# A change to a kernel

A Trainium2 kernel in raw Bass for eight cores. Each change is traced through the code before it is run; then its result is given, and at the end why.

## The inputs

From the reference program:

~~~python
D_MODEL = 1024
BATCH = 1
SEQ = 1024
DEPTH = 1
CHUNK = 64
PLE_DIM = 256
RET_HEADS = 4
RET_QK_DIM = 64
RET_V_DIM = 128
RET_ROT_BASE = 10000.0
ATT_Q_HEADS = 8
ATT_KV_HEADS = 2
ATT_HEAD_DIM = 64
WINDOW = 128
WINDOW_CHUNKS = WINDOW // CHUNK
ROPE_THETA = 500000.0
ROPE_DIM = ATT_HEAD_DIM // 4
D_FF = 2816
CONV_WIDTH = 3
LN_EPS = 1e-5
RMS_EPS = 1e-6
NEG_INF = -1e30
ALPHA = (2.0 * DEPTH) ** 0.25
BETA = (8.0 * DEPTH) ** -0.25
RET_Q_W = RET_HEADS * RET_QK_DIM
RET_V_W = RET_HEADS * RET_V_DIM
ATT_Q_W = ATT_Q_HEADS * ATT_HEAD_DIM
ATT_KV_W = ATT_KV_HEADS * ATT_HEAD_DIM
IN_WIDTHS = (RET_Q_W, RET_Q_W, RET_V_W, RET_V_W, ATT_Q_W, ATT_KV_W, ATT_KV_W)
IN_SCALES = (1.0, 1.0, BETA, 1.0, 1.0, 1.0, BETA)
IN_SPLITS = tuple(int(s) for s in np.cumsum(IN_WIDTHS)[:-1])
IN_COLS = sum(IN_WIDTHS)
MIX_WIDTH = RET_V_W + ATT_Q_W
kernel_name = "hybrid_retention_swa_sink_layer"
_drawn_inputs = setup_inputs
def setup_inputs(seed: int = 0) -> dict:
    key = jax.random.key(seed)
    ks = jax.random.split(key, 16)
    def nrm(k, shape, scale):
        return jax.random.normal(k, shape, jnp.float32) * scale
    x = nrm(ks[0], (BATCH, SEQ, D_MODEL), 1.0)
    p = nrm(ks[1], (DEPTH, BATCH, SEQ, PLE_DIM), 1.0)
    positions = (jax.random.randint(ks[2], (BATCH, 1), 0, 4096, jnp.int32)
                 + jnp.arange(SEQ, dtype=jnp.int32)[None, :])
    col_scale = jnp.concatenate([jnp.full((w,), s, jnp.float32) for w, s in zip(IN_WIDTHS, IN_SCALES)])
    w_in = nrm(ks[3], (DEPTH, D_MODEL, IN_COLS), D_MODEL ** -0.5) * col_scale
    w_out = nrm(ks[4], (DEPTH, MIX_WIDTH, D_MODEL), MIX_WIDTH ** -0.5 * BETA)
    attn_sinks = nrm(ks[5], (DEPTH, ATT_Q_HEADS), 0.5)
    ln1_g = 1.0 + nrm(ks[6], (DEPTH, D_MODEL), 0.02)
    ln1_b = nrm(ks[7], (DEPTH, D_MODEL), 0.02)
    w_up = nrm(ks[8], (DEPTH, D_MODEL, 2 * D_FF), D_MODEL ** -0.5)
    conv_w = nrm(ks[9], (DEPTH, CONV_WIDTH, 2 * D_FF), CONV_WIDTH ** -0.5)
    conv_b = nrm(ks[10], (DEPTH, 2 * D_FF), 0.02)
    w_down = nrm(ks[11], (DEPTH, D_FF, D_MODEL), D_FF ** -0.5 * BETA)
    ln2_g = 1.0 + nrm(ks[12], (DEPTH, D_MODEL), 0.02)
    ln2_b = nrm(ks[13], (DEPTH, D_MODEL), 0.02)
    w_ple_gate = nrm(ks[14], (DEPTH, D_MODEL, D_MODEL), D_MODEL ** -0.5)
    w_ple_proj = nrm(ks[15], (DEPTH, PLE_DIM, D_MODEL), PLE_DIM ** -0.5)
    return {"x": x, "p": p, "positions": positions, "w_in": w_in, "w_out": w_out,
            "attn_sinks": attn_sinks, "ln1_g": ln1_g, "ln1_b": ln1_b, "w_up": w_up,
            "conv_w": conv_w, "conv_b": conv_b, "w_down": w_down, "ln2_g": ln2_g,
            "ln2_b": ln2_b, "w_ple_gate": w_ple_gate, "w_ple_proj": w_ple_proj}
def setup_inputs(seed=0):
    import zlib
    import numpy as np
    out = dict(_drawn_inputs(seed))
    spreads = {}
    factors = {'attn_sinks': 8.0,
     'ln1_g': 2.9,
     'ln1_b': 3.079,
     'conv_b': 7.234,
     'ln2_g': 3.214,
     'ln2_b': 3.055}
    for name, (base, spread) in spreads.items():
        noise = np.random.default_rng([zlib.crc32(name.encode()), seed]).standard_normal(out[name].shape)
        drawn = base * np.exp(spread * noise) if base else spread * noise
        out[name] = __import__('jax').numpy.asarray(drawn.astype(out[name].dtype))
    for name, factor in factors.items():
        out[name] = (out[name] * factor).astype(out[name].dtype)
    return out
~~~

## The kernel

This version passes the check below. Parts that the changes do not touch are left out, as marked.

~~~python
import itertools
import numpy as np
import concourse.bass as bass
from concourse import mybir
from contextlib import ExitStack
P = 128
CORES = 8
TOKENS = 1024
MODEL = 1024
NK = MODEL // P
CHUNK = 64
RET_HEADS, RET_QK, RET_V = 4, 64, 128
PAIRS = RET_HEADS // 2
Q_HEADS, KV_HEADS, HEAD = 8, 2, 64
GROUP = Q_HEADS // KV_HEADS
FF = 2816
NF = FF // P
ROPE_DIM = HEAD // 4
HALF_R, HALF_A = RET_QK // 2, ROPE_DIM // 2
ALPHA = 2.0 ** 0.25
LN_EPS, RMS_EPS = 1e-5, 1e-6
HALO = 2
QW = P + HALO
WIN = 2 * P
Q0 = WIN - QW
PRE_T = TOKENS // P - 2
W = 512
MASKED = -1e30
WARM_UP = 8
ANGLE_MAGIC = 1.5 * 2.0 ** 23
TWO_PI = (6.28125, 1.9340515136718750e-3, 1.2551362e-6)
PI_BELOW = 3.1415925
A_PERM_R, A_PERM_A = 0, P
A_FREQ_R, A_FREQ_A = 2 * P, 2 * P + 1
A_FREQ_PRE = 2 * P + 2
A_END = A_FREQ_PRE + HALF_R
B_QDEC = 0
B_KDEC = B_QDEC + PAIRS * QW
B_KDEC_PRE = B_KDEC + RET_HEADS
B_SDEC = B_KDEC_PRE + PRE_T * RET_HEADS
B_IDENT = B_SDEC + PAIRS
B_DECAY = B_IDENT + P
B_DECAY_H = B_DECAY + RET_HEADS * P
B_END = B_DECAY_H + RET_HEADS * HALO
C_PREV_MASK, C_HALO_KEEP = 0, 1
S_SINK, S_SINK_H, S_LN1 = 2, 6, 8
S_END = S_LN1 + 2 * NK
UNIT = 2048
SLOTS = 14
PREVIOUS = ["xT0", "xT1", "xT2", "x0", "x1", "x2"]
OTHERS = ["xw", "rk_hi", "x0_hi", "x1_hi", "x2_hi", "kx"]
GATES = 4
UNITS = ["rk", "xw", "rk_hi", "akv", "rq", "aq0", "aq1", "rg0", "rg1", "rv0", "rv1", "xT0", "xT1", "xT2", "x0", "x0_hi",
         "x1", "x1_hi", "x2", "x2_hi", "ple", "kx", "out0", "out1", "out2", "out3"]
LEAD = ["rk", "akv"]
LEAD_CUTS = {"rk": (0, 1, 2, 4, 6, NK), "xw": (0, 1, 2, 4, 6, NK), "akv": (0, 2, 4, 6, NK)}
SLOT = {"akv": 0, "rq": 1, "aq0": 2, "aq1": 3, "rg0": 4, "rg1": 5, "xT0": 6, "xT1": 7, "rk": 8, "rv0": 9, "rv1": 10,
        "rk_hi": 11, "xw": 12, "xT2": 13, "x0": 0, "x1": 1, "x2": 2, "x0_hi": 3, "x1_hi": 4, "x2_hi": 5, "kx": 6, "ple": 7,
        "out0": 8, "out1": 11, "out2": 13, "out3": 3}
TURNS = [4, 5, 1, 2, 0, 6, 9, 10, 8, 11]
GATE_HI = [12, 7, 13, 3]
# ... lines 62 to 64 left out
GATE_PARTS = 4
GATE_FROM = 4
# ... lines 67 to 74 left out
SHARED = [u for u in UNITS if u not in PREVIOUS + OTHERS + LEAD]
def build(nc, lead, xw, x_units, w_units, cst_a_in, cst_q_in, cst_b_in, small_in, pos_in, conv_in, ln2, pT_in, out):
    fp32, f32r = mybir.dt.float32, mybir.dt.float32r
    ALU, ACT, AX = mybir.AluOpType, mybir.ActivationFunctionType, mybir.AxisListType
    ctx = ExitStack()
    with ctx:
        offsets = {}
        place = {"next": nc.sbuf_base + (-nc.sbuf_base) % 64}
        def sb(name, shape, dt=fp32):
            t = nc.alloc_sbuf_tensor_at(name, [P] + list(shape), dt, offset=place["next"])
            offsets[t.name] = place["next"]
            size = 4 * int(np.prod(shape))
            place["next"] += size + (-size) % 32
            assert place["next"] <= nc.sbuf_top, name
            return t
        def over(name, first, shape, dt=fp32):
            return nc.alloc_sbuf_tensor_at(name, [P] + list(shape), dt, offset=offsets[first.name])
        def sem(name):
            return ctx.enter_context(nc.semaphore(name))
# ... lines 94 to 97 left out
        cst_a, cst_b = sb("cst_a", [A_END]), sb("cst_b", [B_END])
        small = sb("small", [S_END])
        conv = sb("conv", [NF, 8])
        ones_rms, ones_ln, alpha_ident = sb("ones_rms", [P]), sb("ones_ln", [P]), sb("alpha_ident", [P])
        minus_half, eps_rms, eps_ln = sb("minus_half", [1]), sb("eps_rms", [1]), sb("eps_ln", [1])
# ... lines 103 to 112 left out
        N_TRIG = 2 * WIN + PRE_T * HALF_R
# ... lines 114 to 116 left out
        rk_raw, rq_raw, aq_raw, ak_raw = (sb("rk_raw", [PAIRS, WIN]), sb("rq_raw", [PAIRS, QW]),
                                          sb("aq_raw", [GROUP, QW]), sb("ak_raw", [WIN]))
# ... lines 119 to 135 left out
        probs, probs_h = sb("probs", [2, 4, P]), sb("probs_h", [KV_HEADS, P])
        probsT, probsT_h = sb("probsT", [2, 4, P]), sb("probsT_h", [KV_HEADS, GROUP * HALO])
        stat = sb("stat", [3, 6, 4])
        y_sq, y_normed, y_rstd = sb("y_sq", [2, 2 * QW]), sb("y_normed", [2, 2 * QW]), sb("y_rstd", [2, 2 * QW])
        k_tables = over("k_tables", y_sq, [2, PRE_T, RET_HEADS, HALF_R])
        assert offsets[y_sq.name] + 4 * 2 * PRE_T * RET_HEADS * HALF_R <= place["next"]
        cos_k, sin_k = k_tables[:, 0, :, :, :], k_tables[:, 1, :, :, :]
        place["end"], place["next"] = place["next"], first_half
        conv_ab, g_ff = sb("conv_ab", [2, 2, P]), sb("g_ff", [2, P])
        g_hi, g_lo = sb("g_hi", [4, P], f32r), sb("g_lo", [4, P], f32r)
        down_hi, down_lo = sb("down_hi", [3, MODEL], f32r), sb("down_lo", [3, MODEL], f32r)
        gains = sb("gains", [2, MODEL])
        bn, mean = sb("bn", [2, 6]), sb("mean", [2])
        var2, rstd2 = sb("var2", [1]), sb("rstd2", [1])
# ... lines 150 to 155 left out
        ident = cst_b[:, B_IDENT:B_DECAY]
# ... lines 157 to 165 left out
        trig_r = (cos[:, 0:WIN], sin[:, 0:WIN])
        trig_a = (cos[:, WIN:2 * WIN], sin[:, WIN:2 * WIN])
        trig_pre = tuple(t[:, 2 * WIN:N_TRIG].rearrange("p (t f) -> p t f", t=PRE_T) for t in (cos, sin))
        banks = [ctx.enter_context(nc.psum_tensor(f"bank{j}", [P, W], fp32)) for j in range(8)]
        def bank(j):
            return banks[j][:, :]
        U_BANK, D_BANK, T_BANK, GATE_BANK = ((6, 7), (0, 2)), (3, 1), (6, 7), (0, 2, 3)
        OUT_BANK, GROUPS = (0, 7, 6), (slice(0, 3), slice(3, 6), slice(6, NK))
        PIECES = (slice(0, W), slice(W, W + W // 2), slice(W + W // 2, 2 * W))
        def before(u):
            return next((v for v in reversed(UNITS[:UNITS.index(u)]) if SLOT[v] == SLOT[u]), None)
        landed = {u: sum(SLOT[v] == SLOT[u] and v not in OTHERS + LEAD for v in UNITS[:n + 1])
                  for n, u in enumerate(UNITS)}
        def unit(u, shape, buffer=slots):
            t = buffer[SLOT[u]][:, :]
            return t.rearrange("p (a b) -> p a b", a=shape[0]) if len(shape) == 2 else \
                t.rearrange("p (a b c) -> p a b c", a=shape[0], b=shape[1])
        unit_in = [sem(f"unit_in{j}") for j in range(SLOTS)]
        lead_in = {u: [sem(f"{u}_in{j}") for j in range(len(c) - 1)] for u, c in LEAD_CUTS.items()}
        cst_a_s, cst_q_s, cst_b_s, pos_s, small_s, conv_s, pT_s, gains_s = (
            sem(n) for n in ("cst_a", "cst_q", "cst_b", "pos", "small", "conv", "pT", "gains"))
        out_s = sem("out")
        filled = sem("filled")
        angle_s, sine_s = sem("angle"), sem("sine")
        proj_rk, proj_ak, proj_rq, proj_aq, proj_v, proj_rg = (
            sem("proj_" + n) for n in ("rk", "ak", "rq", "aq", "v", "rg"))
        raw_rk, raw_ak, raw_rq, raw_aq = (sem("raw_" + n) for n in ("rk", "ak", "rq", "aq"))
        swap_rk, swap_ak, swap_rq, swap_aq = (sem("swap_" + n) for n in ("rk", "ak", "rq", "aq"))
        rot_rk, rot_ak, rot_rq, rot_aq = (sem("rot_" + n) for n in ("rk", "ak", "rq", "aq"))
        v_s, v_even_s, silu_s = sem("v"), sem("v_even"), sem("silu")
        rk_hi_s, rk_lo_s, xT_lo_s, x_lo_s, x_hi_s = (
            sem(n) for n in ("rk_hi", "rk_lo", "xT_lo", "x_lo", "x_hi"))
        pre_proj, pre_read, pre_rot, k_hi_s, k_lo_s = (sem(n) for n in ("pre_proj", "pre_read", "pre_rot", "k_hi", "k_lo"))
        kprev_T, kprev_s = sem("kprev_T"), sem("kprev")
        r_score, r_decayed = sem("r_score"), sem("r_decayed")
# ... lines 201 to 217 left out
        FILLS = 8
        GATE_TASKS = GATES * GATE_PARTS
        def gate_part(q):
            return q // GATE_PARTS, slice(q % GATE_PARTS * (UNIT // GATE_PARTS),
                                          (q % GATE_PARTS + 1) * (UNIT // GATE_PARTS))
        def wait_unit(engine, u):
            engine.wait_ge(unit_in[SLOT[u]], 16 * landed[u])
        def lead_tile(u, j):
            a, b = LEAD_CUTS[u][j:j + 2]
            return slots[SLOT[u]][:, a * WIN:b * WIN]
        def lead_part(u, j):
            a, b = LEAD_CUTS[u][j:j + 2]
            flat, at = (xw, 0) if u == "xw" else (lead, LEAD.index(u) * P * UNIT)
            return flat[at + a * P * WIN:at + b * P * WIN].rearrange("(p c) -> p c", p=P)
        def last_use(u):
            kind = u.rstrip("0123456789")
            j = int(u[len(kind):] or 0)
            return {"rk": (pre_proj, PRE_T), "rk_hi": (pre_proj, PRE_T), "xw": (l_x, 1),
                    "akv": (proj_v, 1), "rq": (proj_rq, 1), "aq": (proj_aq, j + 1), "rg": (proj_rg, j + 1),
                    "rv": (st_done, 1), "kx": (st_done, 1),
                    "xT": (pre_proj, 2 * j + 2),
                    "x": (kx_done, NK), "x0_hi": (kx_done, NK), "x1_hi": (kx_done, NK), "x2_hi": (kx_done, NK),
                    "out": (o_done, (1, 2, 2, 3)[j % 4]), "ple": (ple_done, 1),
                    "up": (u_done, 2 * j + 2), "down": (down_lo_s, 2 * j + 2)}[kind]
        block = ctx.enter_context(nc.Block())
        @block.sync
        def _(sp):
            def load(u):
                if before(u):
                    sp.wait_ge(*last_use(before(u)))
                src = x_units[PREVIOUS.index(u)] if u in PREVIOUS else w_units[SHARED.index(u)]
                sp.dma_start(slots[SLOT[u]][:, :], src).then_inc(unit_in[SLOT[u]], 16)
            for j in range(len(LEAD_CUTS["rk"]) - 1):
                sp.dma_start(lead_tile("rk", j), lead_part("rk", j)).then_inc(lead_in["rk"][j], 16)
                if j == 1:
                    sp.dma_start(posi[:, :], pos_in).then_inc(pos_s, 16)
                if j == 2:
                    sp.dma_start(cst_a[:, :], cst_a_in).then_inc(cst_a_s, 16)
            for j in (0, 2):
                sp.dma_start(lead_tile("akv", j), lead_part("akv", j)).then_inc(lead_in["akv"][j], 16)
            load("rq")
            sp.dma_start(cst_b[:, 0:B_IDENT], cst_q_in).then_inc(cst_q_s, 16)
            for u in ("aq0", "aq1", "rg0", "rg1"):
                load(u)
            sp.dma_start(small[:, :], small_in).then_inc(small_s, 16)
            sp.dma_start(cst_b[:, B_IDENT:B_END], cst_b_in).then_inc(cst_b_s, 16)
            for u in UNITS[UNITS.index("rv0"):UNITS.index("ple")]:
                if u not in OTHERS:
                    load(u)
            sp.dma_start(pT[:, :, :], pT_in).then_inc(pT_s, 16)
            sp.dma_start(conv[:, :, :], conv_in).then_inc(conv_s, 16)
            load("ple")
            for u in UNITS[UNITS.index("out0"):]:
                if u == f"up{NF // 2}":
                    sp.wait_ge(l_mean, 1)
                    sp.dma_start(gains[:, :, :], ln2).then_inc(gains_s, 16)
                load(u)
            for n, cols in enumerate(PIECES):
                sp.wait_ge(gt_add, n + 1)
                sp.dma_start(out[:, cols], o[:, cols]).then_inc(out_s, 16)
            sp.wait_ge(out_s, 16 * len(PIECES))
        @block.tensor
        def _(pe):
            mm = nc.tensor.matmul
            def three(dst, a_hi, a_lo, b_hi, b_lo, first, last):
                mm(dst, a_hi, b_hi, start=first, stop=False)
                mm(dst, a_hi, b_lo, start=False, stop=False)
                return mm(dst, a_lo, b_hi, start=False, stop=last)
            def columns(dst, w, x):
                for k in range(NK):
                    last = mm(dst, w(k), x(k), start=k == 0, stop=k == NK - 1)
                return last
            def tokens(dst, x, w):
                for k in range(NK):
                    last = mm(dst, x(k), w(k), start=k == 0, stop=k == NK - 1)
                return last
            def window(k):
                return xT[:, k, :]
            def queries(k):
                return xT[:, k, Q0:WIN]
            pe.wait_ge(filled, 1)
            for _ in range(WARM_UP):
                mm(bank(6)[:, 0:P], ones_rms[:, :], ones_rms[:, :], start=True, stop=True)
            def lead_piece(u, k):
                if k in LEAD_CUTS[u]:
                    pe.wait_ge(lead_in[u][LEAD_CUTS[u].index(k)], 16)
            rk_w, akv_w = unit("rk", (NK, 256)), unit("akv", (NK, 256))
            RK_BANK = (0, 7)
# ... lines 306 to 313 left out
            for k in range(NK):
# ... lines 315 to 318 left out
                for b in range(2):
                    last = mm(bank(2)[:, b * P:(b + 1) * P], xT[:, k, b * P:(b + 1) * P], akv_w[:, k, P:2 * P],
                              start=k == 0 and b == 0, stop=k == NK - 1 and b == 1, skip_group_check=True)
            last.then_inc(proj_v, 1)
            def project(u, dst, done, between=None):
                wait_unit(pe, u)
                w = unit(u, (NK, 256))
                for n in range(2):
                    last = columns(dst[:, n * QW:(n + 1) * QW], lambda k: w[:, k, n * P:(n + 1) * P], queries)
                    if n == 0 and between is not None:
                        between()
                last.then_inc(done, 1)
            pe.wait_ge(cst_a_s, 16)
            perm_r, perm_a = cst_a[:, A_PERM_R:A_PERM_A], cst_a[:, A_PERM_A:A_FREQ_R]
            pe.wait_ge(raw_rk, 2)
            mm(bank(3), perm_r, rk_raw[:, :, :].rearrange("p n t -> p (n t)"), start=True, stop=True)\
                .then_inc(swap_rk, 1)
            def swap_k():
                pe.wait_ge(raw_ak, 1)
                mm(bank(5)[:, 0:WIN], perm_a, ak_raw[:, :], start=True, stop=True).then_inc(swap_ak, 1)
            def swap_r():
                pe.wait_ge(raw_rq, 1)
                mm(bank(0)[:, 0:2 * QW], perm_r, rq_raw[:, :, :].rearrange("p n t -> p (n t)"), start=True,
                   stop=True).then_inc(swap_rq, 1)
            def swap_q(j):
                pe.wait_ge(raw_aq, j + 1)
                mm(bank((1, 4)[j])[:, 0:2 * QW], perm_a, aq_raw[:, 2 * j:2 * j + 2, :].rearrange("p n t -> p (n t)"),
                   start=True, stop=True).then_inc(swap_aq, 1)
            project("rq", bank(4), proj_rq, swap_k)
            project("aq0", bank(6), proj_aq, swap_r)
            project("aq1", bank(7), proj_aq, lambda: swap_q(0))
            pe.wait_ge(rot_ak, 1)
            project("rg0", bank(5), proj_rg, lambda: swap_q(1))
            project("rg1", bank(6), proj_rg)
            def att_scores():
                pe.wait_ge(rot_rq, 1)
                pe.wait_ge(rot_aq, 2)
                pe.wait_ge(v_s, 1)
                for e in range(2):
                    dst = bank(1 + e).rearrange("p (c g k) -> p c g k", c=2, g=KV_HEADS)
                    runs = [(0, P, CHUNK), (CHUNK, CHUNK, CHUNK)] if e == 0 else [(0, P, P)]
                    for cp in range(2):
                        for at, key, size in runs:
                            last = mm(dst[:, cp, :, at:at + size],
                                      aqT[:, e, 2 * cp:2 * cp + 2, :].rearrange("p c i -> p (c i)"),
                                      akT[:, :, key:key + size], start=True, stop=True)
                    last.then_inc(a_score, 1)
                mm(bank(0)[0:GROUP * HALO, 0:2 * P].rearrange("p (g k) -> p g k", g=KV_HEADS),
                   aqT_h[:, :, :].rearrange("p c i -> p (c i)"), akT[:, :, 0:P], start=True, stop=True)\
                    .then_inc(a_score, 1)
            rv_w = [unit(f"rv{p}", (NK, 256)) for p in range(PAIRS)]
            for b in range(2):
                pe.wait_ge(rot_rk, 1) if b == 0 else pe.wait_ge(rot_aq, 2)
                for p in range(PAIRS):
                    wait_unit(pe, f"rv{p}")
# ... lines 374 to 378 left out
                last.then_inc(proj_v, 1)
            def transpose(dst, src, rows=P):
                return nc.tensor.transpose(dst, src, ident[0:rows, 0:rows])
            pe.wait_ge(cst_b_s, 16)
# ... lines 383 to 392 left out
            PRE_BANK = (7, 0)
            for t in range(PRE_T):
                if t == 0:
                    pe.wait_ge(raw_aq, 2)
                    pe.wait_ge(rk_lo_s, 1)
                elif t == 1:
# ... lines 399 to 460 left out
            def retention_out(h):
                return bank(1 + h // 2)[:, (h % 2) * QW:(h % 2 + 1) * QW]
            def values_of(block, h):
                return rv[:, block, h * RET_V:(h + 1) * RET_V]
# ... lines 465 to 480 left out
            OUT_TILES = [range(g.start, g.stop) for g in GROUPS]
            def out_part(n, heads, first, last):
                for k in heads:
                    for m in OUT_TILES[n]:
                        w = unit(f"out{m // 2}", (NK, 256))
                        i = m - OUT_TILES[n][0]
                        ins = mm(bank(OUT_BANK[n])[:, i * QW:(i + 1) * QW], w[:, k, (m % 2) * P:(m % 2 + 1) * P],
                                 mixT[:, k, :], start=first and k == heads[0] and i == 0,
                                 stop=last and k == heads[-1] and m == OUT_TILES[n][-1], skip_group_check=True)
                return ins
# ... lines 491 to 505 left out
            out_part(1, range(4, 5), True, False)
            pe.wait_ge(filled, FILLS)
            for p in range(PAIRS):
                pe.wait_ge(r_sq, p + 1)
                mm(bank(3 + 2 * p)[:, 0:2 * QW], ones_rms[:, :], y_sq[:, p, :], start=True, stop=True).then_inc(r_ms, 1)
            out_part(1, range(5, NK), False, False)
            wait_unit(pe, "out3")
            out_part(2, range(4, NK), True, False)
            mean_dst = bank(4)[:, 0:QW]
            def mean_part(heads, last):
                for k in heads:
                    ins = mm(mean_dst, w_mean[:, k, :], mixT[:, k, :], start=False, stop=last and k == heads[-1])
                return ins
# ... lines 519 to 525 left out
            pe.wait_ge(r_mix, 2)
            mean_part(range(2, 4), True).then_inc(l_mean, 1)
            for n in range(3):
                out_part(n, range(2, 4), False, True).then_inc(o_done, 1)
            for n in range(3):
                pe.wait_ge(l_sq, n + 1)
# ... lines 532 to 556 left out
            def down(f):
                pe.wait_ge(down_lo_s, f + 1)
                pe.wait_ge(g_hi_s, f + 1)
                def high(half):
                    cols = slice(half * W, (half + 1) * W)
                    mm(bank(D_BANK[half]), g_hi[:, f % 4, :], down_hi[:, f % 3, cols], start=f == 0, stop=False)
                    mm(bank(D_BANK[half]), g_hi[:, f % 4, :], down_lo[:, f % 3, cols], start=False, stop=False)
                    if f == 0:
                        for k in range(4 * half, 4 * half + 4):
                            mm(bank(D_BANK[half])[:, (k % 4) * P:(k % 4 + 1) * P], hT[:, k, HALO:QW],
                               alpha_ident[:, :], start=False, stop=False)
                def low(half):
                    cols = slice(half * W, (half + 1) * W)
                    if half == 0:
                        pe.wait_ge(g_lo_s, f + 1)
                    return mm(bank(D_BANK[half]), g_lo[:, f % 4, :], down_hi[:, f % 3, cols], start=False,
                              stop=f == NF - 1)
# ... lines 574 to 618 left out
        def _(act):
            A = nc.scalar.activation
            steps = {"n": 0}
            def copy(dst, src):
                return A(dst, src, ACT.Copy)
            def split_hi(dst, u):
                act.wait_ge(unit_in[SLOT[u]], 16 * landed[u])
                return copy(dst, slots[SLOT[u]][:, :])
            for j in range(len(LEAD_CUTS["xw"]) - 1):
                act.dma_start(lead_tile("xw", j), lead_part("xw", j)).then_inc(lead_in["xw"][j], 16)
            for j in (1, 3):
                act.dma_start(lead_tile("akv", j), lead_part("akv", j)).then_inc(lead_in["akv"][j], 16)
            act.wait_ge(filled, 1)
            copy(newton[:, 0:P], ones_rms[:, :])
            for n in range(PAIRS):
                act.wait_ge(proj_rk, n + 1)
                copy(rk_raw[:, n, :], bank((0, 7)[n])[:, 0:WIN]).then_inc(raw_rk, 1)
            copy(rk_hi, slots[SLOT["rk"]][:, :]).then_inc(rk_hi_s, 1)
            act.wait_ge(angle_s, 1)
            A(sin[:, :], sin[:, :], ACT.Sin).then_inc(sine_s, 1)
            A(cos[:, :], cos[:, :], ACT.Sin, scale=0.5).then_inc(sine_s, 1)
            act.wait_ge(proj_ak, 1)
            copy(ak_raw[:, :], bank(1)[:, 0:WIN]).then_inc(raw_ak, 1)
            act.wait_ge(proj_v, 1)
            copy(av[:, :, :].rearrange("p b e -> p (b e)"), bank(2)[:, 0:256]).then_inc(v_s, 1)
            act.wait_ge(proj_rq, 1)
            copy(rq_raw[:, :, :].rearrange("p n t -> p (n t)"), bank(4)[:, 0:2 * QW]).then_inc(raw_rq, 1)
            for j in range(2):
                act.wait_ge(proj_aq, j + 1)
                copy(aq_raw[:, 2 * j:2 * j + 2, :].rearrange("p n t -> p (n t)"), bank(6 + j)[:, 0:2 * QW])\
                    .then_inc(raw_aq, 1)
            for j in range(PRE_T // 2):
                split_hi(tall_hi[f"xT{j}"], f"xT{j}").then_inc(x_hi_s, 1)
            def flat_split(j):
                act.wait_ge(*last_use(before(f"x{j}_hi")))
                split_hi(flat_hi[f"x{j}"], f"x{j}").then_inc(x_hi_s, 1)
            def exps(n, src, dst, rows, blocks):
                act.wait_ge(a_max, n + 1)
                for b in range(blocks):
                    A(dst[0:rows, b, :], src[0:rows, b * P:(b + 1) * P], ACT.Exp, bias=stat[0:rows, n, 1, b:b + 1],
                      scale=HEAD ** -0.5, accum_out=stat[0:rows, n, 2, b:b + 1])
                A(stat[0:rows, n, 4, 0:blocks], stat[0:rows, n, 3, 0:blocks], ACT.Exp).then_inc(a_exp, 1)
# ... lines 661 to 670 left out
            for j in range(2):
                act.wait_ge(proj_rg, j + 1)
                A(gate_r[:, 2 * j:2 * j + 2, :].rearrange("p n t -> p (n t)"), bank(5 + j)[:, 0:2 * QW], ACT.Silu)\
                    .then_inc(silu_s, 1)
# ... lines 675 to 683 left out
            for e in range(2):
                copy(mixT[:, 4:8, HALO + e * CHUNK:HALO + (e + 1) * CHUNK],
                     bank(4)[:, e * 256:(e + 1) * 256].rearrange("p (c i) -> p c i", c=GROUP))
            copy(mixT[:, 4:8, 0:HALO], bank(5)[:, 0:8].rearrange("p (c i) -> p c i", c=GROUP)).then_inc(a_mix, 1)
            def take_kx(k):
                act.wait_ge(kx_done, k + 1)
                copy(kx[:, k, :], bank((7, 0)[k % 2])[:, 0:256]).then_inc(kx_s, 1)
# ... lines 691 to 701 left out
            def rsqrt(y, v, eps):
                A(y, v, ACT.Ln, bias=eps).then_inc(act_s, 1)
                steps["n"] += 1
                act.wait_ge(act_s, steps["n"])
                return A(y, y, ACT.Exp, scale=-0.5)
            act.wait_ge(filled, FILLS)
            for p in range(PAIRS):
                act.wait_ge(r_ms, p + 1)
# ... lines 710 to 720 left out
            def down_split(f):
                if f % 2 == 0:
                    wait_unit(act, f"down{f // 2}")
                if f >= 3:
                    act.wait_ge(d_done, f - 2)
                copy(down_hi[:, f % 3, :], unit(f"down{f // 2}", (2, MODEL))[:, f % 2, :]).then_inc(down_hi_s, 1)
            def conv_first(f, part):
                act.wait_ge(u_done, 2 * f + part + 1)
                if f >= 2 and part == 0:
                    act.wait_ge(g_mul, f - 1)
                par = conv[:, f, part * 4:part * 4 + 4]
                A(conv_ab[:, f % 2, part, :], bank(U_BANK[f % 2][part])[:, HALO:QW], ACT.Identity,
                  scale=par[:, 2:3], bias=par[:, 3:4]).then_inc(c_init, 1)
            def gate_high(q):
                j, cols = gate_part(q)
                wait_unit(act, f"gate{j}")
                copy(gate_hi[j][:, cols], slots[SLOT[f"gate{j}"]][:, cols]).then_inc(gate_hi_s, 1)
# ... lines 738 to 747 left out
            act.wait_ge(n_rstd, 1)
            A(diag[:, :], ident, ACT.Identity, scale=rstd2[:, :]).then_inc(n_diag, 1)
            for half in range(2):
                act.wait_ge(n_T, half + 1)
# ... lines 752 to 757 left out
        def _(dve):
            V = nc.vector
            steps = {"n": 0}
            def own(ins):
                ins.then_inc(dve_s, 1)
                steps["n"] += 1
            def settle():
                dve.wait_ge(dve_s, steps["n"])
            def split_lo(dst, src, hi):
                return V.tensor_tensor(dst, src, hi.bitcast(fp32), ALU.subtract)
            def unit_lo(u, hi):
                return split_lo(parts[SLOT[u]][:, :], slots[SLOT[u]][:, :], hi)
            dve.wait_ge(pos_s, 16)
            dve.wait_ge(cst_a_s, 16)
            own(V.tensor_copy(pos[:, :], posi[:, :]))
            settle()
# ... lines 774 to 798 left out
            dve.wait_ge(rk_hi_s, 1)
            split_lo(rk_lo, slots[SLOT["rk"]][:, :], rk_hi).then_inc(rk_lo_s, 1)
            dve.wait_ge(sine_s, 2)
            own(V.tensor_tensor(cos[:, :], cos[:, :], cos[:, :], ALU.mult))
            settle()
            own(V.tensor_scalar(cos[:, :], cos[:, :], -2.0, 1.0, ALU.mult, ALU.add))
            settle()
            def rotate(raw, swapped, trig, toks, n, products_read=None):
                if products_read is not None:
                    dve.wait_ge(*products_read)
                width = toks.stop - toks.start
                c, s = (t[:, toks].unsqueeze(1).to_broadcast([P, n, width]) for t in trig)
                a, b = (t[:, 0:n * width].rearrange("p (n t) -> p n t", n=n) for t in (by_cos, by_sin))
                own(V.tensor_tensor(a, raw, c, ALU.mult))
                own(V.tensor_tensor(b, swapped.rearrange("p (n t) -> p n t", n=n), s, ALU.mult))
                settle()
                return a, b
            dve.wait_ge(raw_rk, 2)
            dve.wait_ge(swap_rk, 1)
            a, b = rotate(rk_raw[:, :, :], bank(3), trig_r, slice(0, WIN), PAIRS)
            V.tensor_tensor(rkT[:, :, :], a, b, ALU.add).then_inc(rot_rk, 1)
            dve.wait_ge(raw_ak, 1)
            dve.wait_ge(swap_ak, 1)
            dve.wait_ge(filled, FILLS)
            a, b = rotate(ak_raw[:, :].unsqueeze(1), bank(5)[:, 0:WIN], trig_a, slice(0, WIN), 1, (rot_rk, 1))
            for g in range(KV_HEADS):
                rows = slice(g * HEAD, (g + 1) * HEAD)
                last = V.tensor_tensor(akT[rows, g, :], a[rows, 0, :], b[rows, 0, :], ALU.add)
            last.then_inc(rot_ak, 1)
            dve.wait_ge(cst_q_s, 16)
            def tables(view, c):
                shape = [P, PRE_T, RET_HEADS, HALF_R]
                return V.tensor_tensor(view, c.unsqueeze(2).to_broadcast(shape),
                                       k_decay_pre.unsqueeze(3).to_broadcast(shape), ALU.mult)
            own(tables(cos_k, trig_pre[0]))
            own(tables(sin_k, trig_pre[1]))
            dve.wait_ge(raw_rq, 1)
            dve.wait_ge(swap_rq, 1)
            a, b = rotate(rq_raw[:, :, :], bank(0)[:, 0:2 * QW], trig_r, slice(Q0, WIN), PAIRS, (rot_ak, 1))
            own(V.tensor_tensor(rq_rot[:, :, :], a, b, ALU.add))
            settle()
            for s in range(2):
                rows = slice(s * RET_QK, (s + 1) * RET_QK)
                last = V.tensor_tensor(rqT[rows, :, s, :], rq_rot[rows, :, :], q_decay[rows, :, :], ALU.mult)
            last.then_inc(rot_rq, 1)
            for j in range(2):
                dve.wait_ge(raw_aq, j + 1)
                dve.wait_ge(swap_aq, j + 1)
                a, b = rotate(aq_raw[:, 2 * j:2 * j + 2, :], bank((1, 4)[j])[:, 0:2 * QW], trig_a, slice(Q0, WIN), 2,
                              (rot_aq, 1) if j else None)
                V.tensor_tensor(aqT_h[:, 2 * j:2 * j + 2, :], a[:, :, 0:HALO], b[:, :, 0:HALO], ALU.add)
                for e in range(2):
                    cols = slice(HALO + e * CHUNK, HALO + (e + 1) * CHUNK)
                    last = V.tensor_tensor(aqT[:, e, 2 * j:2 * j + 2, :], a[:, :, cols], b[:, :, cols], ALU.add)
                last.then_inc(rot_aq, 1)
            def tall_lo(j):
                dve.wait_ge(x_hi_s, j + 1)
                unit_lo(f"xT{j}", tall_hi[f"xT{j}"]).then_inc(xT_lo_s, 1)
            def flat_lo(j):
                dve.wait_ge(x_hi_s, PRE_T // 2 + j + 1)
                unit_lo(f"x{j}", flat_hi[f"x{j}"]).then_inc(x_lo_s, 1)
            tall_lo(0)
            tall_lo(1)
            def att_max(n, scores, snk, rows, blocks):
                s = scores[0:rows, :].rearrange("p (b k) -> p b k", k=P)
                top, neg, rest = (stat[0:rows, n, j, 0:blocks] for j in (0, 1, 3))
                own(V.reduce_max(top, s, AX.X))
                settle()
                own(V.scalar_tensor_tensor(out=top, in0=top, scalar=HEAD ** -0.5, in1=snk, op0=ALU.mult, op1=ALU.max))
                settle()
                own(V.tensor_tensor(rest, snk, top, ALU.subtract))
                settle()
                V.tensor_scalar(neg, top, -1.0, None, ALU.mult).then_inc(a_max, 1)
            def att_normalise(n, dst, rows, blocks):
                dve.wait_ge(a_exp, n + 1)
                total = stat[0:rows, n, 5, 0:blocks]
                own(V.tensor_tensor(total, stat[0:rows, n, 2, 0:blocks], stat[0:rows, n, 4, 0:blocks], ALU.add))
                settle()
                own(V.reciprocal(total, total))
                settle()
                V.tensor_tensor(dst, dst, total.unsqueeze(2).to_broadcast([rows, blocks, P]), ALU.mult)\
                    .then_inc(a_prob, 1)
# ... lines 881 to 897 left out
            def pre_lo(t):
                dve.wait_ge(k_hi_s, t + 1)
                split_lo(k_lo[:, t, :], k_pre[:, t, :], k_hi[:, t, :]).then_inc(k_lo_s, 1)
# ... lines 901 to 922 left out
            V.tensor_tensor(k_prev[:, :].rearrange("p (n d) -> p n d", n=RET_HEADS),
                            bank(3)[:, 0:256].rearrange("p (n d) -> p n d", n=RET_HEADS),
                            k_decay.unsqueeze(2).to_broadcast([P, RET_HEADS, RET_QK]), ALU.mult).then_inc(kprev_s, 1)
            dve.wait_ge(r_score, 1)
            V.tensor_tensor(score[:, :, :], bank(1).rearrange("p (h i) -> p h i", h=RET_HEADS), decayT, ALU.mult)\
# ... lines 928 to 931 left out
            def row_sums(j):
                wait_unit(dve, f"out{j}")
                own(V.reduce_sum(w_sums[:, j, :], unit(f"out{j}", (NK, 256)), AX.X))
# ... lines 935 to 953 left out
            def refine(y, v, eps, tmp):
                own(V.scalar_tensor_tensor(out=tmp, in0=y, scalar=-0.5, in1=y, op0=ALU.mult, op1=ALU.mult))
                settle()
                own(V.scalar_tensor_tensor(out=tmp, in0=v, scalar=eps, in1=tmp, op0=ALU.add, op1=ALU.mult))
                settle()
                own(V.scalar_tensor_tensor(out=y, in0=tmp, scalar=1.5, in1=y, op0=ALU.add, op1=ALU.mult))
                settle()
# ... lines 961 to 982 left out
            def by_tile(x):
                return x.unsqueeze(2).to_broadcast([P, NK, HALO])
# ... lines 985 to 1000 left out
            def down_rest(f):
                dve.wait_ge(down_hi_s, f + 1)
                split_lo(down_lo[:, f % 3, :], unit(f"down{f // 2}", (2, MODEL))[:, f % 2, :], down_hi[:, f % 3, :])\
                    .then_inc(down_lo_s, 1)
            def conv_taps(f, part):
                dve.wait_ge(c_init, 2 * f + part + 1)
                par = conv[:, f, part * 4:part * 4 + 4]
                c = conv_ab[:, f % 2, part, :]
                for back in (1, 2):
                    u = bank(U_BANK[f % 2][part])[:, HALO - back:QW - back]
                    last = V.scalar_tensor_tensor(out=c, in0=u, scalar=par[:, 2 - back:3 - back], in1=c, op0=ALU.mult,
                                                  op1=ALU.add)
                    if back == 1:
                        own(last)
                        settle()
                last.then_inc((c_a, c_done)[part], 1)
# ... lines 1017 to 1029 left out
            def gate_low(q):
                j, cols = gate_part(q)
                dve.wait_ge(gate_hi_s, q + 1)
                split_lo(parts[SLOT[f"gate{j}"]][:, cols], slots[SLOT[f"gate{j}"]][:, cols], gate_hi[j][:, cols])\
                    .then_inc(gate_lo_s, 1)
# ... lines 1035 to 1046 left out
            settle()
            V.tensor_scalar(var2[:, :], mean[:, 1:2], LN_EPS, None, ALU.add).then_inc(n_var, 1)
            dve.wait_ge(gains_s, 16)
            for half in range(2):
# ... lines 1051 to 1071 left out
        def _(pool):
            G = nc.gpsimd
            fills = [(ones_rms[:, :], 1.0 / RET_V), (akT[:, :, :], 0.0), (rqT[:, :, :, :], 0.0),
                     (ones_ln[:, :], 1.0 / MODEL), (minus_half[:, :], -0.5),
                     (eps_rms[:, :], RMS_EPS), (eps_ln[:, :], LN_EPS)]
            for dst, value in fills:
                G.memset(dst, value).then_inc(filled, 1)
            pool.wait_ge(cst_b_s, 16)
            G.tensor_scalar(alpha_ident[:, :], ident, ALPHA, None, ALU.mult).then_inc(filled, 1)
            pool.wait_ge(filled, FILLS)
            def split_lo(dst, src, hi):
                return G.tensor_tensor(dst, src, hi.bitcast(fp32), ALU.subtract)
            def unit_lo(u, hi):
                return split_lo(parts[SLOT[u]][:, :], slots[SLOT[u]][:, :], hi)
            pool.wait_ge(v_s, 1)
            G.tensor_copy(v_even[0:CHUNK, :], av[0:CHUNK, 1, :]).then_inc(v_even_s, 1)
            G.tensor_copy(v_even[CHUNK:P, :], av[CHUNK:P, 0, :]).then_inc(v_even_s, 1)
            pool.wait_ge(v_even_s, 2)
            pool.wait_ge(n_var, 1)
            G.tensor_tensor(rstd2[:, :], var2[:, :], minus_half[:, :], ALU.pow).then_inc(n_rstd, 1)
def constants():
    a = np.zeros((P, A_END), np.float64)
    d = np.arange(P) % RET_QK
    swap_r = np.arange(P) - d + (d + HALF_R) % RET_QK
    swap_a = np.arange(P) - d + np.where(d < ROPE_DIM, (d + HALF_A) % ROPE_DIM, d)
    a[swap_r, A_PERM_R + np.arange(P)] = 1.0
    a[swap_a, A_PERM_A + np.arange(P)] = 1.0
    ret = 10000.0 ** -(np.arange(HALF_R, dtype=np.float32) * np.float32(1 / (HALF_R - 1))).astype(np.float64)
    att = 500000.0 ** -(np.arange(HALF_A, dtype=np.float32) / HALF_A).astype(np.float64)
    a[:, A_FREQ_R] = np.where(d < HALF_R, -1.0, 1.0) * ret[d % HALF_R]
    a[:, A_FREQ_A] = np.where(d < ROPE_DIM, np.where(d < HALF_A, -1.0, 1.0) * att[d % HALF_A], 0.0)
    a[:, A_FREQ_PRE:A_END] = ret
    gamma = 1.0 - 2.0 ** (-5.0 - np.arange(RET_HEADS))
    scale = RET_QK ** -0.5
    b = np.zeros((P, B_END), np.float64)
    b[:, B_IDENT:B_DECAY] = np.eye(P)
    i, j = np.arange(P)[None, :], np.arange(P)[:, None]
    same, later = i // CHUNK == j // CHUNK, i // CHUNK > j // CHUNK
    in_query = np.concatenate([np.arange(P - HALO, P), np.arange(P)])
    to_state = PRE_T * P - 1.0 - np.arange(PRE_T * P).reshape(PRE_T, P).T
    for h, g in enumerate(gamma):
        decay = np.where(same, g ** np.abs(i - j), np.where(later, g ** np.maximum(i - j, 0), 0.0))
        decay = decay * g ** -(i + 1.0) * scale
        b[:, B_DECAY + h * P:B_DECAY + (h + 1) * P] = decay
        b[:, B_DECAY_H + h * HALO:B_DECAY_H + (h + 1) * HALO] = decay[:, P - HALO:P]
        p, s = divmod(h, 2)
        b[s * RET_QK:(s + 1) * RET_QK, B_QDEC + p * QW:B_QDEC + (p + 1) * QW] = g ** (in_query + 1.0)
        b[s * RET_QK:(s + 1) * RET_QK, B_SDEC + p] = g ** P
        b[:, B_KDEC + h] = g ** (P - 1.0 - np.arange(P)) * scale
        b[:, B_KDEC_PRE + h:B_SDEC:RET_HEADS] = g ** to_state * scale
    return a.astype(np.float32), b.astype(np.float32)
def kernel(x, p, positions, w_in, w_out, attn_sinks, ln1_g, ln1_b, w_up, conv_w, conv_b,
# ... lines 1124 to 1131 left out
    def by_partition(w):
        return w.reshape(-1, P, w.shape[1]).transpose(1, 0, 2).reshape(P, -1)
    heads = np.arange(Q_HEADS * HEAD).reshape(KV_HEADS, GROUP, HEAD).transpose(1, 0, 2).reshape(-1)
    aq = w_in[:, 1536 + heads]
# ... lines 1136 to 1146 left out
    def cut(w, u):
        return np.concatenate([w[:, i * WIN:j * WIN].reshape(-1) for i, j in itertools.pairwise(LEAD_CUTS[u])])
# ... lines 1149 to 1155 left out
    cst_a, cst_b = constants()
# ... lines 1157 to 1162 left out
    ln2 = a(np.tile(np.stack([np.asarray(t)[0] for t in (ln2_g, ln2_b)]), (P, 1, 1)))
# ... lines 1164 to 1167 left out
    for c in range(CORES):
        t0 = c * P
        before, window = x_all[t0:t0 + PRE_T * P], x_all[t0 + PRE_T * P:t0 + front + P]
# ... lines 1171 to 1174 left out
        in_maps.append({
# ... lines 1176 to 1178 left out
            "pos_in": a(np.concatenate([np.tile(pos_all[t0 + PRE_T * P:t0 + front + P], (P, 1)),
# ... lines 1180 to 1184 left out
    args = {n: nc.dram_tensor(n, t.shape, mybir.dt.from_np(t.dtype), kind="ExternalInput").ap()
            for n, t in in_maps[0].items()}
    args["out"] = nc.dram_tensor("out", (P, MODEL), mybir.dt.float32, kind="ExternalOutput").ap()
# ... lines 1188 to 1191 left out
~~~

## The check

Each version is built for the chip and then run in the instruction-level simulator with its race detector on. The run must end, and the outputs must be finite and agree with the reference within bounds. A version can fail by a data race, a semaphore race, a deadlock, NaN or inf, wrong values, a read of memory that it has not written, or a refusal by the build. The simulator fills memory that was never written with NaN and refuses most reads of bytes that still belong to an earlier tile.

## Change 1, to the kernel above

~~~diff
--- before.py
+++ after.py
@@ -30,9 +30,7 @@
 ANGLE_MAGIC = 1.5 * 2.0 ** 23
 TWO_PI = (6.28125, 1.9340515136718750e-3, 1.2551362e-6)
 PI_BELOW = 3.1415925
-A_PERM_R, A_PERM_A = 0, P
-A_FREQ_R, A_FREQ_A = 2 * P, 2 * P + 1
-A_FREQ_PRE = 2 * P + 2
+A_FREQ_R, A_FREQ_A, A_FREQ_PRE = 0, 1, 2
 A_END = A_FREQ_PRE + HALF_R
 B_QDEC = 0
 B_KDEC = B_QDEC + PAIRS * QW
@@ -140,6 +138,10 @@
         k_tables = over("k_tables", y_sq, [2, PRE_T, RET_HEADS, HALF_R])
         assert offsets[y_sq.name] + 4 * 2 * PRE_T * RET_HEADS * HALF_R <= place["next"]
         cos_k, sin_k = k_tables[:, 0, :, :, :], k_tables[:, 1, :, :, :]
+        swapped = over("swapped", probs, [2 * WIN + WIN + (PAIRS + GROUP) * QW])
+        rk_sw, ak_sw = swapped[:, 0:2 * WIN], swapped[:, 2 * WIN:3 * WIN]
+        rq_sw = swapped[:, 3 * WIN:3 * WIN + PAIRS * QW]
+        aq_sw = [swapped[:, 3 * WIN + (PAIRS + 2 * j) * QW:3 * WIN + (PAIRS + 2 * j + 2) * QW] for j in range(2)]
         place["end"], place["next"] = place["next"], first_half
         conv_ab, g_ff = sb("conv_ab", [2, 2, P]), sb("g_ff", [2, P])
         g_hi, g_lo = sb("g_hi", [4, P], f32r), sb("g_lo", [4, P], f32r)
@@ -185,12 +187,12 @@
         cst_a_s, cst_q_s, cst_b_s, pos_s, small_s, conv_s, pT_s, gains_s = (
             sem(n) for n in ("cst_a", "cst_q", "cst_b", "pos", "small", "conv", "pT", "gains"))
         out_s = sem("out")
-        filled = sem("filled")
+        filled, alpha_s = sem("filled"), sem("alpha")
         angle_s, sine_s = sem("angle"), sem("sine")
         proj_rk, proj_ak, proj_rq, proj_aq, proj_v, proj_rg = (
             sem("proj_" + n) for n in ("rk", "ak", "rq", "aq", "v", "rg"))
         raw_rk, raw_ak, raw_rq, raw_aq = (sem("raw_" + n) for n in ("rk", "ak", "rq", "aq"))
-        swap_rk, swap_ak, swap_rq, swap_aq = (sem("swap_" + n) for n in ("rk", "ak", "rq", "aq"))
+        swap_rk, swap_ak, swap_rq, swap_aq0, swap_aq1 = (sem("swap_" + n) for n in ("rk", "ak", "rq", "aq0", "aq1"))
         rot_rk, rot_ak, rot_rq, rot_aq = (sem("rot_" + n) for n in ("rk", "ak", "rq", "aq"))
         v_s, v_even_s, silu_s = sem("v"), sem("v_even"), sem("silu")
         rk_hi_s, rk_lo_s, xT_lo_s, x_lo_s, x_hi_s = (
@@ -320,35 +322,18 @@
                     last = mm(bank(2)[:, b * P:(b + 1) * P], xT[:, k, b * P:(b + 1) * P], akv_w[:, k, P:2 * P],
                               start=k == 0 and b == 0, stop=k == NK - 1 and b == 1, skip_group_check=True)
             last.then_inc(proj_v, 1)
-            def project(u, dst, done, between=None):
+            def project(u, dst, done):
                 wait_unit(pe, u)
                 w = unit(u, (NK, 256))
                 for n in range(2):
                     last = columns(dst[:, n * QW:(n + 1) * QW], lambda k: w[:, k, n * P:(n + 1) * P], queries)
-                    if n == 0 and between is not None:
-                        between()
                 last.then_inc(done, 1)
-            pe.wait_ge(cst_a_s, 16)
-            perm_r, perm_a = cst_a[:, A_PERM_R:A_PERM_A], cst_a[:, A_PERM_A:A_FREQ_R]
+            project("rq", bank(4), proj_rq)
+            project("aq0", bank(6), proj_aq)
             pe.wait_ge(raw_rk, 2)
-            mm(bank(3), perm_r, rk_raw[:, :, :].rearrange("p n t -> p (n t)"), start=True, stop=True)\
-                .then_inc(swap_rk, 1)
-            def swap_k():
-                pe.wait_ge(raw_ak, 1)
-                mm(bank(5)[:, 0:WIN], perm_a, ak_raw[:, :], start=True, stop=True).then_inc(swap_ak, 1)
-            def swap_r():
-                pe.wait_ge(raw_rq, 1)
-                mm(bank(0)[:, 0:2 * QW], perm_r, rq_raw[:, :, :].rearrange("p n t -> p (n t)"), start=True,
-                   stop=True).then_inc(swap_rq, 1)
-            def swap_q(j):
-                pe.wait_ge(raw_aq, j + 1)
-                mm(bank((1, 4)[j])[:, 0:2 * QW], perm_a, aq_raw[:, 2 * j:2 * j + 2, :].rearrange("p n t -> p (n t)"),
-                   start=True, stop=True).then_inc(swap_aq, 1)
-            project("rq", bank(4), proj_rq, swap_k)
-            project("aq0", bank(6), proj_aq, swap_r)
-            project("aq1", bank(7), proj_aq, lambda: swap_q(0))
-            pe.wait_ge(rot_ak, 1)
-            project("rg0", bank(5), proj_rg, lambda: swap_q(1))
+            project("aq1", bank(7), proj_aq)
+            project("rg0", bank(5), proj_rg)
+            pe.wait_ge(raw_aq, 1)
             project("rg1", bank(6), proj_rg)
             def att_scores():
                 pe.wait_ge(rot_rq, 1)
@@ -562,6 +547,7 @@
                     mm(bank(D_BANK[half]), g_hi[:, f % 4, :], down_hi[:, f % 3, cols], start=f == 0, stop=False)
                     mm(bank(D_BANK[half]), g_hi[:, f % 4, :], down_lo[:, f % 3, cols], start=False, stop=False)
                     if f == 0:
+                        pe.wait_ge(alpha_s, 1)
                         for k in range(4 * half, 4 * half + 4):
                             mm(bank(D_BANK[half])[:, (k % 4) * P:(k % 4 + 1) * P], hT[:, k, HALO:QW],
                                alpha_ident[:, :], start=False, stop=False)
@@ -630,23 +616,38 @@
                 act.dma_start(lead_tile("akv", j), lead_part("akv", j)).then_inc(lead_in["akv"][j], 16)
             act.wait_ge(filled, 1)
             copy(newton[:, 0:P], ones_rms[:, :])
+            def swap(dst, src, done, half, heads):
+                for at in heads:
+                    for a, b in ((at, at + half), (at + half, at)):
+                        act.dma_start(dst[a:a + half, :], src[b:b + half, :]).then_inc(done, 16)
+            BLOCKS = (0, RET_QK)
             for n in range(PAIRS):
                 act.wait_ge(proj_rk, n + 1)
                 copy(rk_raw[:, n, :], bank((0, 7)[n])[:, 0:WIN]).then_inc(raw_rk, 1)
+            act.wait_ge(raw_rk, 2)
+            act.wait_ge(filled, FILLS)
+            swap(rk_sw, rk_raw[:, :, :].rearrange("p n t -> p (n t)"), swap_rk, HALF_R, BLOCKS)
             copy(rk_hi, slots[SLOT["rk"]][:, :]).then_inc(rk_hi_s, 1)
             act.wait_ge(angle_s, 1)
             A(sin[:, :], sin[:, :], ACT.Sin).then_inc(sine_s, 1)
             A(cos[:, :], cos[:, :], ACT.Sin, scale=0.5).then_inc(sine_s, 1)
             act.wait_ge(proj_ak, 1)
             copy(ak_raw[:, :], bank(1)[:, 0:WIN]).then_inc(raw_ak, 1)
+            act.wait_ge(raw_ak, 1)
+            swap(ak_sw, ak_raw[:, :], swap_ak, HALF_A, BLOCKS)
             act.wait_ge(proj_v, 1)
             copy(av[:, :, :].rearrange("p b e -> p (b e)"), bank(2)[:, 0:256]).then_inc(v_s, 1)
             act.wait_ge(proj_rq, 1)
             copy(rq_raw[:, :, :].rearrange("p n t -> p (n t)"), bank(4)[:, 0:2 * QW]).then_inc(raw_rq, 1)
+            act.wait_ge(raw_rq, 1)
+            swap(rq_sw, rq_raw[:, :, :].rearrange("p n t -> p (n t)"), swap_rq, HALF_R, BLOCKS)
             for j in range(2):
                 act.wait_ge(proj_aq, j + 1)
                 copy(aq_raw[:, 2 * j:2 * j + 2, :].rearrange("p n t -> p (n t)"), bank(6 + j)[:, 0:2 * QW])\
                     .then_inc(raw_aq, 1)
+                act.wait_ge(raw_aq, j + 1)
+                swap(aq_sw[j], aq_raw[:, 2 * j:2 * j + 2, :].rearrange("p n t -> p (n t)"), (swap_aq0, swap_aq1)[j],
+                     HALF_A, BLOCKS)
             for j in range(PRE_T // 2):
                 split_hi(tall_hi[f"xT{j}"], f"xT{j}").then_inc(x_hi_s, 1)
             def flat_split(j):
@@ -814,13 +815,13 @@
                 settle()
                 return a, b
             dve.wait_ge(raw_rk, 2)
-            dve.wait_ge(swap_rk, 1)
-            a, b = rotate(rk_raw[:, :, :], bank(3), trig_r, slice(0, WIN), PAIRS)
+            dve.wait_ge(swap_rk, 64)
+            a, b = rotate(rk_raw[:, :, :], rk_sw, trig_r, slice(0, WIN), PAIRS)
             V.tensor_tensor(rkT[:, :, :], a, b, ALU.add).then_inc(rot_rk, 1)
             dve.wait_ge(raw_ak, 1)
-            dve.wait_ge(swap_ak, 1)
+            dve.wait_ge(swap_ak, 64)
             dve.wait_ge(filled, FILLS)
-            a, b = rotate(ak_raw[:, :].unsqueeze(1), bank(5)[:, 0:WIN], trig_a, slice(0, WIN), 1, (rot_rk, 1))
+            a, b = rotate(ak_raw[:, :].unsqueeze(1), ak_sw, trig_a, slice(0, WIN), 1, (rot_rk, 1))
             for g in range(KV_HEADS):
                 rows = slice(g * HEAD, (g + 1) * HEAD)
                 last = V.tensor_tensor(akT[rows, g, :], a[rows, 0, :], b[rows, 0, :], ALU.add)
@@ -833,8 +834,8 @@
             own(tables(cos_k, trig_pre[0]))
             own(tables(sin_k, trig_pre[1]))
             dve.wait_ge(raw_rq, 1)
-            dve.wait_ge(swap_rq, 1)
-            a, b = rotate(rq_raw[:, :, :], bank(0)[:, 0:2 * QW], trig_r, slice(Q0, WIN), PAIRS, (rot_ak, 1))
+            dve.wait_ge(swap_rq, 64)
+            a, b = rotate(rq_raw[:, :, :], rq_sw, trig_r, slice(Q0, WIN), PAIRS, (rot_ak, 1))
             own(V.tensor_tensor(rq_rot[:, :, :], a, b, ALU.add))
             settle()
             for s in range(2):
@@ -843,8 +844,8 @@
             last.then_inc(rot_rq, 1)
             for j in range(2):
                 dve.wait_ge(raw_aq, j + 1)
-                dve.wait_ge(swap_aq, j + 1)
-                a, b = rotate(aq_raw[:, 2 * j:2 * j + 2, :], bank((1, 4)[j])[:, 0:2 * QW], trig_a, slice(Q0, WIN), 2,
+                dve.wait_ge((swap_aq0, swap_aq1)[j], 64)
+                a, b = rotate(aq_raw[:, 2 * j:2 * j + 2, :], aq_sw[j], trig_a, slice(Q0, WIN), 2,
                               (rot_aq, 1) if j else None)
                 V.tensor_tensor(aqT_h[:, 2 * j:2 * j + 2, :], a[:, :, 0:HALO], b[:, :, 0:HALO], ALU.add)
                 for e in range(2):
@@ -1072,13 +1073,14 @@
         def _(pool):
             G = nc.gpsimd
             fills = [(ones_rms[:, :], 1.0 / RET_V), (akT[:, :, :], 0.0), (rqT[:, :, :, :], 0.0),
-                     (ones_ln[:, :], 1.0 / MODEL), (minus_half[:, :], -0.5),
+                     (swapped[:, :], 0.0), (ones_ln[:, :], 1.0 / MODEL), (minus_half[:, :], -0.5),
                      (eps_rms[:, :], RMS_EPS), (eps_ln[:, :], LN_EPS)]
             for dst, value in fills:
                 G.memset(dst, value).then_inc(filled, 1)
+            pool.wait_ge(filled, FILLS)
             pool.wait_ge(cst_b_s, 16)
-            G.tensor_scalar(alpha_ident[:, :], ident, ALPHA, None, ALU.mult).then_inc(filled, 1)
-            pool.wait_ge(filled, FILLS)
+            G.tensor_scalar(alpha_ident[:, :], ident, ALPHA, None, ALU.mult).then_inc(alpha_s, 1)
+            pool.wait_ge(alpha_s, 1)
             def split_lo(dst, src, hi):
                 return G.tensor_tensor(dst, src, hi.bitcast(fp32), ALU.subtract)
             def unit_lo(u, hi):
@@ -1092,10 +1094,6 @@
 def constants():
     a = np.zeros((P, A_END), np.float64)
     d = np.arange(P) % RET_QK
-    swap_r = np.arange(P) - d + (d + HALF_R) % RET_QK
-    swap_a = np.arange(P) - d + np.where(d < ROPE_DIM, (d + HALF_A) % ROPE_DIM, d)
-    a[swap_r, A_PERM_R + np.arange(P)] = 1.0
-    a[swap_a, A_PERM_A + np.arange(P)] = 1.0
     ret = 10000.0 ** -(np.arange(HALF_R, dtype=np.float32) * np.float32(1 / (HALF_R - 1))).astype(np.float64)
     att = 500000.0 ** -(np.arange(HALF_A, dtype=np.float32) / HALF_A).astype(np.float64)
     a[:, A_FREQ_R] = np.where(d < HALF_R, -1.0, 1.0) * ret[d % HALF_R]
~~~

### Trace

1. Hunks in order.
- Constants: `A_PERM_R`, `A_PERM_A` go; `A_FREQ_R, A_FREQ_A, A_FREQ_PRE = 0, 1, 2`; `A_END` becomes 34.
- `swapped` is laid over `probs`, with views `rk_sw`, `ak_sw`, `rq_sw`, `aq_sw[0..1]`.
- Semaphores: `alpha_s` is added; `swap_aq` splits into `swap_aq0`, `swap_aq1`.
- PE: four kinds of permutation matmul go (banks 3, 5, 0, 1, 4), with waits on `cst_a_s`, `raw_ak`, `raw_rq`, `raw_aq` and `rot_ak`; `raw_rk` 2 moves before aq1; `raw_aq` 1 is put before rg1.
- `down`: a wait on `alpha_s` at f == 0.
- ACT: function `swap`, four DMAs per call, five calls, with waits on `raw_*` and `filled`.
- DVE: the swapped operand comes from SBUF, with waits at 64.
- Pool: memset of `swapped`; `alpha_ident` counts on `alpha_s`.
- `constants()`: the permutation columns go.

2. Constants. `a` has 34 columns: 0 and 1 for the two frequencies, 2 to 33 for `ret`, which has HALF_R = 32 entries. The printed writers use `A_FREQ_R`, `A_FREQ_A` and `A_FREQ_PRE:A_END`. `cst_a` is `[A_END]`, loaded by `cst_a_in`. `perm_r` and `perm_a` were the only printed PE readers, so the dropped PE wait on `cst_a_s` guards nothing printed. DVE keeps `dve.wait_ge(cst_a_s, 16)`.

3. Size of `swapped`. 2·256 + 256 + (2 + 4)·130 = 1548 floats, 6192 bytes. `probs` is 2·4·128 = 1024 floats, `probs_h` 256, `probsT` 1024, each a multiple of 32 bytes, so `swapped` ends at float 268 of `probsT`. It stops short of `stat`, `y_sq` and `k_tables`. Views: rk 0:512, ak 512:768, rq 768:1028, aq0 1028:1288, aq1 1288:1548. They are disjoint and in bounds.

4. Can the attention data overwrite a swapped row still wanted? `exps` begins with `act.wait_ge(a_max, n + 1)`, and `a_max` comes from DVE on scores that PE makes after `pe.wait_ge(rot_aq, 2)`. The second `rot_aq` follows the `settle()` of the last product that reads `aq_sw[1]`. `probsT` follows `probs`. Every read of `swapped` is therefore ordered before those writes. Early tensors whose placement is in the left-out lines (`newton`) cannot be judged here.

5. Fill count. The memsets are ones_rms, akT, rqT, swapped, ones_ln, minus_half, eps_rms, eps_ln: 8, equal to `FILLS = 8`. The old code had 7 plus the alpha operation. ones_rms stays first, so `wait_ge(filled, 1)` means what it did. `pool.wait_ge(filled, FILLS)` depends on nothing but Pool, so it is reached.

6. Did anyone get cst_b or `alpha_ident` through `filled`? `alpha_ident` is read in `high` at f == 0, now after `pe.wait_ge(alpha_s, 1)`; half 0 and half 1 both wait for 1, which stays met. DVE reads `q_decay`, `k_decay_pre` and `k_decay` after `cst_q_s`. `decayT` is read after `r_score`, which PE issues after its own `cst_b_s` wait. ACT's `ident` for `diag` follows `n_rstd`, issued by Pool after `cst_b_s`. Each is covered. `down` is partly left out, but this reader is printed.

7. DMA row maps. For HALF_R = 32, at = 0: rows 0:32 take 32:64 and 32:64 take 0:32; at = 64: 64:96 take 96:128 and the reverse. All 128 rows are written, as `(d + HALF_R) % RET_QK` did. For HALF_A = 8: 0:8, 8:16, 64:72, 72:80. The other rows hold the memset zero. Does that change values? There `A_FREQ_A` is 0.0 for d ≥ 16, the sine factor was zero in the old product also, and zero is finite. The sum is unchanged.

8. Does each DMA see finished data? For rk, ACT issues after `act.wait_ge(raw_rk, 2)`, both copies done, and after `act.wait_ge(filled, FILLS)`, so the memset has landed. ak, rq and aq wait for `raw_ak` 1, `raw_rq` 1 and `raw_aq` j + 1 in turn. The filled wait lies earlier in the same ACT stream and covers them. Sources and destinations are SBUF, same dtype, plain copies, legal from ACT.

9. Can 64 be met early? Four DMAs × 16 = 64 on each of five separate semaphores. The Trainium skill (DMA: Bandwidth & Descriptors) warns that an intermediate count on a shared semaphore does not tell which DMA landed. Here 64 is the full sum, so no partial mix reaches it, and aq0 and aq1 no longer share one. DVE then reads two SBUF operands starting at partition 0, with shapes [128,2,256], [128,1,256], [128,2,130]; element counts 512, 256, 260 fit.

10. PSUM on PE. rq goes to bank 4, aq0 to bank 6 (only the warm-up before, same engine). aq1 goes to bank 7, which held rk pair 1: `pe.wait_ge(raw_rk, 2)` stands before it. rg0 goes to bank 5, whose printed earlier user was the removed swap_k. rg1 goes to bank 6, read by ACT as aq0: `pe.wait_ge(raw_aq, 1)` comes first. Each reuse follows its reader.

11. Later banks without the old waits. `att_scores` writes banks 1, 2 and 0. Bank 1 was read by ACT into `ak_raw`; the chain raw_ak, DVE, rot_aq 2 orders it. Bank 2 has `v_s`. Bank 0 was read before raw_rk 2. For t == 0 of the pre pass, bank 7 has `raw_aq` 2. The rv loop's destination is left out; its b == 1 wait on rot_aq 2 still follows `dve.wait_ge(raw_rq, 1)`, so bank 4's ACT read is ordered too.

12. The removed `pe.wait_ge(rot_ak, 1)` also ordered akT for PE. Is that lost? The DVE rq rotation has `products_read` = `(rot_ak, 1)`, so DVE waits for it before `rot_rq`, and `att_scores` waits for `rot_rq` 1. The order survives by that chain.

13. Cycle check. ACT needs proj_rk, filled, then angle_s (DVE, before its swap wait), proj_ak, proj_v, proj_rq, proj_aq. PE's rq and aq0 need only loads, aq1 needs raw_rk 2, rg0 only its unit, rg1 needs raw_aq 1. DVE waits for rk_hi_s and sine_s, which ACT issues without any DVE wait beyond angle_s, then the swaps. The graph runs forward; slot releases (`proj_rq`, `proj_aq`, `proj_rg`) keep their counts.

14. Weighing. No fault was found in the printed lines. The riskiest new access is the ACT DMA into `swapped`, aliasing `probs`; `act.wait_ge(filled, FILLS)` closes its start and `pe.wait_ge(rot_aq, 2)` closes its end. What remains is an unseen early tenant of that storage or an unseen `alpha_ident` reader. The version is expected to pass.

Verdict before the run: it passes the check (chance of passing: 83 in 100).

### Result

The version passed the check. It also gave the right result on a Trainium2 chip.

## Why change 1 passed

A near version failed with a semaphore race:

~~~text
SemaphoreRace: DVE (I-2229) waits for semaphore $154 swap_aq >= 64, which can be met by Activation (I-1779) (incremented it to 16), Activation (I-1780) (incremented it to 32), Activation (I-1781) (incremented it to 48), Activation (I-1782) (incremented it to 64) and also by Activation (I-1786) (incremented it to 80), Activation (I-1787) (incremented it to 96), Activation (I-1788) (incremented it to 112), Activation (I-1789) (incremented it to 128): on hardware the wait may pass after either.
~~~

From that version to this one:

~~~diff
--- before.py
+++ after.py
@@ -193,5 +193,5 @@
             sem("proj_" + n) for n in ("rk", "ak", "rq", "aq", "v", "rg"))
         raw_rk, raw_ak, raw_rq, raw_aq = (sem("raw_" + n) for n in ("rk", "ak", "rq", "aq"))
-        swap_rk, swap_ak, swap_rq, swap_aq = (sem("swap_" + n) for n in ("rk", "ak", "rq", "aq"))
+        swap_rk, swap_ak, swap_rq, swap_aq0, swap_aq1 = (sem("swap_" + n) for n in ("rk", "ak", "rq", "aq0", "aq1"))
         rot_rk, rot_ak, rot_rq, rot_aq = (sem("rot_" + n) for n in ("rk", "ak", "rq", "aq"))
         v_s, v_even_s, silu_s = sem("v"), sem("v_even"), sem("silu")
@@ -647,5 +647,6 @@
                     .then_inc(raw_aq, 1)
                 act.wait_ge(raw_aq, j + 1)
-                swap(aq_sw[j], aq_raw[:, 2 * j:2 * j + 2, :].rearrange("p n t -> p (n t)"), swap_aq, HALF_A, BLOCKS)
+                swap(aq_sw[j], aq_raw[:, 2 * j:2 * j + 2, :].rearrange("p n t -> p (n t)"), (swap_aq0, swap_aq1)[j],
+                     HALF_A, BLOCKS)
             for j in range(PRE_T // 2):
                 split_hi(tall_hi[f"xT{j}"], f"xT{j}").then_inc(x_hi_s, 1)
@@ -844,5 +845,5 @@
             for j in range(2):
                 dve.wait_ge(raw_aq, j + 1)
-                dve.wait_ge(swap_aq, 64 * (j + 1))
+                dve.wait_ge((swap_aq0, swap_aq1)[j], 64)
                 a, b = rotate(aq_raw[:, 2 * j:2 * j + 2, :], aq_sw[j], trig_a, slice(Q0, WIN), 2,
                               (rot_aq, 1) if j else None)
~~~

The likeliest place to break was the pair of swaps for `aq_sw[0]` and `aq_sw[1]`. Each call of `swap` issues four DMAs (two heads, two directions) with `.then_inc(done, 16)`, 64 in all. ACT issues the second group after `act.wait_ge(raw_aq, j + 1)`, which waits for a copy and not for the first group's DMAs, so both groups can be in flight at once.

This version gives each group its own semaphore, `(swap_aq0, swap_aq1)[j]`, and DVE waits with `dve.wait_ge((swap_aq0, swap_aq1)[j], 64)`. Only the four DMAs of that group increment it, so 64 means that all four have landed.

The near version put all eight on `swap_aq` and waited for `64 * (j + 1)`. Its message names the first wait, `swap_aq >= 64`: I-1779 to I-1782 bring the count to 64, and I-1786 to I-1789 bring it to 128, so early counts of the second group can stand in for missing ones of the first. The message states the rule. The Trainium skill's DMA page agrees: two DMAs in flight on one semaphore can pass a wait before the earlier one has landed. The near wait for 128 needed all eight.

The near version was not run on a chip, as far as is shown; this one gave the right result there.

The trace in hindsight. The forecast was right. Step 9 decided it: it counted "Four DMAs × 16 = 64 on each of five separate semaphores" and noted that aq0 and aq1 "no longer share one", which is what the near version lacked. 

Some steps rested on left-out lines: step 4 on the early tenants of the aliased storage, step 6 on where `r_score` is issued, step 10 on earlier users of banks 4, 5 and 6, step 11 on the destination of the rv loop, and step 13 on where `angle_s` is incremented.

The result settles for this run the doubts of step 14: no unseen tenant of the `probs` storage and no unseen reader of `alpha_ident` broke the check.

To carry over. When one operation becomes several DMAs per group and two groups can be in flight together, check that a wait for the first group's total uses a semaphore that only that group's DMAs increment, or that the second group is issued after the first has landed.
